# A change to a kernel

A Trainium2 kernel in raw Bass. Each change is traced through the code before it is run; then its result is given, and at the end why.

## The inputs

From the reference program:

~~~python
D_MODEL = 1024
BATCH = 1
SEQ = 512
DEPTH = 2
MEM_LEN = 256
N_MIXERS = 3
HEAD_DIM = 64
N_MIX_HEADS = 12
MIX_WIDTH = N_MIX_HEADS * HEAD_DIM
N_MEM_HEADS = 4
MEM_WIDTH = N_MEM_HEADS * HEAD_DIM
OUT_WIDTH = MIX_WIDTH + MEM_WIDTH
Q_BLOCK = 128
MLA_Q_RANK = 256
MLA_KV_RANK = 128
MLA_NOPE_DIM = 64
MLA_ROPE_DIM = 32
MLA_QK_DIM = MLA_NOPE_DIM + MLA_ROPE_DIM
MLA_V_DIM = 64
ROPE_THETA = 10000.0
MOBA_BLOCK = 256
MOBA_TOPK = 3
D_FF = 2816
CONV_WIDTH = 3
EPS = 1e-6
POS_OFFSET_MAX = 1024
FOX_IN = 3 * MIX_WIDTH + N_MIX_HEADS + MEM_WIDTH
MLA_IN = MLA_Q_RANK + MLA_KV_RANK + MLA_ROPE_DIM + MEM_WIDTH
MOBA_IN = 3 * MIX_WIDTH + MEM_WIDTH
DEPTH_2 = 1
ATTN_WIDTH = D_MODEL // 2
N_Q_HEADS = ATTN_WIDTH // HEAD_DIM
N_KV_HEADS = N_Q_HEADS // 4
Q_PER_KV = N_Q_HEADS // N_KV_HEADS
WINDOW = 128
BLOCK = 128
CONV_CH = D_MODEL // 4
CONV_WIDTH_2 = 31
MEM_WIDTH_2 = D_MODEL // 4
N_MEM_HEADS_2 = MEM_WIDTH_2 // HEAD_DIM
MIX_WIDTH_2 = ATTN_WIDTH + CONV_CH + MEM_WIDTH_2
def setup_inputs(seed=0):
    out = dict(first_inputs(seed))
    for name, value in second_inputs(seed + 1).items():
        if name != "x":
            out[name + "_2"] = value
    return out
def setup_inputs(seed=0):
    import zlib
    import numpy as np
    out = dict(_drawn_inputs(seed))
    spreads = {}
    factors = {'mem_norm': 8.0,
     'mem_q_gain': 8.0,
     'mem_k_gain': 8.0,
     'fox_q_gain': 4.802,
     'fox_k_gain': 4.248,
     'mla_qa_norm': 8.0,
     'mla_kva_norm': 5.012,
     'mla_q_gain': 8.0,
     'mla_k_gain': 8.0,
     'ffn_conv_b': 5.217,
     'g_ffn1_2': 3.58,
     'g_mix_2': 3.976,
     'g_q_2': 8.0,
     'g_k_2': 8.0,
     'sinks_2': 200.0,
     'b_dw_2': 33.816,
     'g_conv_ln_2': 30.685,
     'b_conv_ln_2': 64.0,
     'g_mem_2': 8.0,
     'g_mq_2': 8.0,
     'g_mk_2': 8.0,
     'g_ffn2_2': 3.858}
    for name, (base, spread) in spreads.items():
        noise = np.random.default_rng([zlib.crc32(name.encode()), seed]).standard_normal(out[name].shape)
        drawn = base * np.exp(spread * noise) if base else spread * noise
        out[name] = jnp.asarray(drawn.astype(out[name].dtype))
    for name, factor in factors.items():
        out[name] = (out[name] * factor).astype(out[name].dtype)
    return out
~~~

## The kernel

This version passes the check below. Parts that the changes do not touch are left out, as marked.

~~~python
from contextlib import ExitStack
import numpy as np
from concourse import mybir
F32 = mybir.dt.float32
F32R = mybir.dt.float32r
BF16 = mybir.dt.bfloat16
I32 = mybir.dt.int32
ALU = mybir.AluOpType
ACT = mybir.ActivationFunctionType
AX = mybir.AxisListType.X
T = 512
MEM = 256
D = 1024
KC = D // 128
# ... lines 15 to 29 left out
BLK_ORDER = (0, 1, 2, 3, 4, 5, 6, 7)
# ... lines 31 to 38 left out
def out_parts(first, late):
    return ([(c, first, late) for c in range(OPEN)] + [(c, late, 8) for c in range(OPEN)]
            + [(c, first, 8) for c in range(OPEN, 8)])
def up_cols(what, g):
    return (384 * g, 384 * g + 128, 384 * g + 256, None) if what == "mla_q" else tuple(range(512 * g, 512 * g + 512, 128))
def weight_plan():
    t = []
    def out(name, layer, col, rows=8, row0=0):
# ... lines 47 to 56 left out
    def wide(name, layer, cols, rows=8):
# ... lines 58 to 60 left out
    def opened(name, layer, order, parts):
        for c, n0, n1 in parts:
            for k in order[n0:n1]:
                t.append((name, layer, 128 * k, 128 * c))
    def rows(n0, n1):
        return [(c, n0, n1) for c in range(8)]
# ... lines 67 to 87 left out
    for what, c in BLK_GROUPS:
        if what == "row":
# ... lines 90 to 96 stand in the diff
          ("f2", 8), ("mq0", 1), ("mq1", 1), ("foxq", 1), ("gq2", 1), ("gmq2", 1), ("mlaq", 1),
          ("mk0", 1), ("mk1", 1), ("foxk", 1), ("gk2", 1), ("gmk2", 1), ("mlak", 1), ("qa", 2), ("kva", 1),
          ("bf", 12), ("db", 2), ("lg", 2), ("lb", 2), ("sink", 8), ("fr", 24), ("gr", 32),
          ("dw", 62), ("cw0", 132), ("cb0", 44), ("cw1", 132), ("cb1", 44)]
def param_plan():
    at, n = {}, 0
    for name, k in PARAMS:
        at[name] = n
# ... lines 105 to 107 left out
    def __init__(self, nc, ctx, clock):
        self.nc, self.ctx, self.sems, self.count, self.value = nc, ctx, {}, {}, {}
        self.clock, self.when = clock, {}
    def mark(self, name, key, sem=None):
        sem = sem or name
        if sem not in self.sems:
# ... lines 114 to 120 left out
    def sem(self, name):
        return self.sems[name]
class Once:
    def __init__(self, eng):
        self.eng, self.seen = eng, {}
    def wait_ge(self, sem, value):
        if self.seen.get(sem, 0) < value:
            self.seen[sem] = value
            self.eng.wait_ge(sem, value)
class Local:
    def __init__(self, sem):
        self.sem, self.n = sem, 0
    def up(self):
        self.n += 1
        return 1
class Slots:
    def __init__(self, n, need):
        self.n, self.at, self.of, self.before, self.need = n, -1, {}, {}, need
        self.freed = [[] for _ in range(n)]
    def take(self, key, freed, slot=None):
        if slot is None:
            self.at = (self.at + 1) % self.n
            slot = self.at
        self.need(self.freed[slot])
        self.of[key], self.before[key] = slot, self.freed[slot]
        self.freed[slot] = freed
        return slot
class Step:
    def __init__(self, kind, key, a):
        self.kind, self.key, self.a = kind, key, a
RAISES = {
# ... lines 152 to 158 stand in the diff
    "evac": ("evac.act",),
# ... lines 160 to 169 left out
    "pscore": ("pscore.pe",),
    "pmax": ("pmax.dve",),
    "pexp": ("pexp.act",),
    "pturn": ("pturn.pe",),
    "pcopya": ("pcopy.dve",),
    "pcopyb": ("pcopy.act",),
    "pvals": ("pvals.pe",),
    "psink": ("psink.act",),
    "precip": ("precip.dve",),
    "pbcast": ("pbcast.pe",),
# ... lines 180 to 207 left out
def program(nc, io):
    with ExitStack() as ctx:
        def sb(name, shape, dt=F32):
            return ctx.enter_context(nc.sbuf_tensor(name, shape, dt))
        def sem(name):
            return ctx.enter_context(nc.semaphore(name))
# ... lines 214 to 218 left out
        SEL = CB[0:76, 384:396]
        EPSC = sb("EPSC", [128, 2])
        NSINK = sb("NSINK", [128, 8])
# ... lines 222 to 231 left out
        IDENT, ONES2 = CONST[:, 0:128], CONST[:, 128:130]
# ... lines 233 to 237 left out
        QR = sb("QR", [128, 5, 16])
# ... lines 239 to 263 left out
        PP = [mb(f"PP{i}", [128, T]) for i in range(4)]
        PT = [mb(f"PT{i}", [128, T]) for i in range(2)]
# ... lines 266 to 268 left out
        VP = [mb(f"VP{i}", [128, 4, 256], F32, own) for i in range(2)]
# ... lines 270 to 272 left out
        YQ = [mb(f"YQ{i}", [128, 16, 96], F32, own) for i in range(2)]
        YK = mb("YK", [128, 16, 96], F32, own)
# ... lines 275 to 280 left out
        BQ, BK = wide_pair("BQ", [128, 4, T]), wide_pair("BK", [128, T])
# ... lines 282 to 293 left out
        PAR = sb("PAR", [128, NPAR])
# ... lines 295 to 301 stand in the diff
        lo, hi = slice(0, 64), slice(64, 128)
        def par(name, i=0, rows=slice(0, 128), n=1):
# ... lines 304 to 306 left out
        done = Signals(nc, ctx, now)
        s_par, s_parb, s_const, s_cb, s_tri = (sem(n) for n in ("s_par", "s_parb", "s_const", "s_cb", "s_tri"))
        s_x = [sem(f"s_x{c}") for c in range(KC)]
# ... lines 310 to 312 left out
        v_in, a_in, g_in = Local(sem("s_dve_in")), Local(sem("s_act_in")), Local(sem("s_pool_in"))
# ... lines 314 to 317 left out
        pend, polls, side, credit, pace, inside, order = [], [], [], [0.0], [0.0], [False], [0]
        def after(n, f):
            order[0] += 1
            pend.append((now[0] + n, order[0], f))
        def when(tokens, f, lag=0):
# ... lines 323 to 353 left out
        def idle():
            if not side or not side_step():
                now[0] += 1
                settle()
            assert now[0] < 1e5
# ... lines 359 to 361 left out
        def ready(tokens, lag=3):
            return all(t in done.value and done.when.get(t, 0) <= now[0] - lag for t in tokens)
        def until(tokens, lag=3):
            while not ready(tokens, lag) and (side or pend or polls):
                idle()
        def need(tokens):
            for t in tokens:
                while t not in done.value:
                    due = [x for x in polls if all(y in done.value for y in x[0])]
                    if due:
                        polls.remove(due[0])
                        due[0][2]()
                    elif pend:
                        first_pending()
                    elif side and not inside[0]:
                        side_step()
                    else:
# ... lines 379 to 385 stand in the diff
            for name in RAISES[kind]:
                done.mark(name, key)
# ... lines 388 to 390 left out
        def pick(n, among):
# ... lines 392 to 397 stand in the diff
            wanted[0] = max(wanted[0], n)
            while splits_at[0] <= min(wanted[0], n_units - 1):
# ... lines 400 to 408 left out
            def __init__(self, name, layer, col, rhs, freed, N=T, row0=0, ks=None):
                self.name, self.layer, self.col, self.rhs, self.N, self.row0 = name, layer, col, rhs, N, row0
                self.ks, self.at = ks or range(len(rhs)), 0
                self.g = dense_at[0]
                dense_at[0] += 1
                self.bank = psum.take(("dense", self.g), freed(self.g), pick(1, ring)[0])
                held.add(self.bank)
# ... lines 416 to 443 left out
            def __init__(self, name, layer, cols, parts, outs, banks, freed):
                self.name, self.layer, self.cols, self.parts, self.outs = name, layer, cols, parts, outs
                self.g = dense_at[0]
                dense_at[0] += 1
                self.banks = [("wide", self.g, b) for b in banks]
                for key in self.banks:
                    psum.take(key, freed(self.g), key[2])
# ... lines 451 to 486 left out
        def dense(name, layer, col, rhs, freed, N=T, row0=0):
# ... lines 488 to 493 left out
        class Norm:
            def __init__(self, name, X, gain, N=T, acc=None, free=None, parts=None):
                self.name, self.X, self.gain, self.N, self.free = name, X, gain, N, free
                self.acc = ACC[:, :] if acc is None else acc
                self.parts = parts or (lambda c: (HNh[:, c, :], HNl[:, c, :]))
                self.out, self.got, self.summed = [], [], False
            def part(self, c, free, lag=0):
# ... lines 501 to 505 left out
                if lag:
                    after(lag, low)
                else:
                    low()
            def fed(self, c):
                return ("feed.dve", (self.name, c))
# ... lines 512 to 523 stand in the diff
                        self.part(c, free)
# ... lines 525 to 534 left out
            def scaled(self, g, b):
                self.total()
                step("scale", g, norm=self, bank=b)
        n_att = [0]
        class Pair:
# ... lines 540 to 548 stand in the diff
        def mem_pairs(m, c0, got, R, g):
# ... lines 550 to 557 stand in the diff
                self.id = n_att[0]
                n_att[0] += 1
            def out(self, chunk):
                return (AOH[:, chunk, :], AOL[:, chunk, :], [("pmix.dve", (self.id, chunk))])
            def last(self, n, signal):
                return (signal, (self.id, n, 3))
            def back(self, n, i, d):
                f = 4 * n + i - d
                return (self.id, f // 4, f % 4) if f >= 0 else None
            def score(self, n, i):
# ... lines 568 to 608 stand in the diff
                    need([("precip.dve", jkey)])
                    aux = aux_bank(("pbcast", jkey), [("pspread.act", ckey)])
                    step("pbcast", jkey, S=PSTAT[pstats.of[jkey]], bank=aux)
                    def spread():
                        x = tmp.take(("pmix", ckey), [("pmix.dve", ckey)])
# ... lines 614 to 626 stand in the diff
                free = self.free(job.chunk)
                need(free)
# ... lines 629 to 631 left out
            def run(self):
                scored = turned = None
                flat = [(n, i) for n in range(len(self.jobs)) for i in range(4)]
                for tile in flat + [None, None]:
# ... lines 636 to 644 left out
                    scored, turned = tile, scored
# ... lines 646 to 651 left out
        def row_chunks(name, layer, order, n0, n1, rhs):
# ... lines 653 to 658 stand in the diff
        def projection(name, layer, order, first, late, rhs, norm, att):
            opened = {}
            def fed(d, c):
# ... lines 662 to 668 stand in the diff
                        until([att.last(len(att.jobs) - 1, "pscore.pe")], 0)
                        ring[:] = [0, 1, 2, 3, 4, 5]
                    opened[c] = Group(name, layer, 128 * c, rhs, lambda g, c=c: [("project.dve", (name, layer, c, first))],
                                      ks=order[first:])
                for k in order[n0:n1]:
                    until(rhs[k][2])
                    opened[c].put(1)
# ... lines 676 to 688 stand in the diff
                    cols = ((gate, 128 * c), (up, off + 128 * c))
                    freed = [[("conv.dve", (key, x))] for x in range(2)] if conv else [[("silu.act", key)], [("gated.mul", key)]]
                    opened = [dense(n, layer, col, last.out, f) for (n, col), f in zip(cols, freed)] if first else []
# ... lines 692 to 723 left out
        def wide(norm, name, cols, outs, banks, copies, use, freed=lambda g: [], take=lambda g: (None, []), halves=1, lag=3):
# ... lines 725 to 742 left out
        def up(name, p, parts, copies, take, each):
            g, n0, cols = dense_at[0], tiles_at[0], up_cols(name, p)
            dense_at[0] += 1
            tiles_at[0] += UT * len(parts)
            width, units = 128 * sum(c is not None for c in cols), [n0 // UT + k for k in range(len(parts))]
            for k in range(len(parts)):
                for x, c in enumerate(cols):
                    assert plan[n0 + UT * k + x] == (None if c is None else (name, 0, 128 * k, c))
            split_to(units[-1] + AHEAD)
            for part in parts:
                need(part[2])
            dst, before = take(g)
            def evac(t, bank):
                need(before)
                step("evac", (g, t), copies=copies(dst, t, PS[bank][:, 0:width]), before=before,
                     got=[("dense", (g, t)), ("rnorm.dve", (g_lat, 0))])
                each(g, dst, t)
            for t in range(4):
                bank = pick(1, aux_ring)[0]
                psum.take(("up", g, t), [("evac.act", (g, t))], bank)
                step("up", (g, t), n=n0, parts=parts, t=t, out=PS[bank][:, 0:width])
                done.mark("dense", (g, t), "dense")
                if t == 3:
                    for u in units:
                        done.value["unit", u] = done("dense", (g, t))
                        done.when["unit", u] = now[0]
                    split_to(units[-1] + 1 + AHEAD)
                after(0.3, lambda t=t, bank=bank: evac(t, bank))
                beat(len(parts) * width / T)
            return g
        def take_y(bufs, last):
            def take(g):
                i = ys.take(g, [("qturn.pe", (g, last))])
                return bufs[i], ys.before[g]
            return take
        class Form:
            def __init__(self, squares, roots, scales, rots=()):
                self.squares, self.roots, self.scales, self.rots = squares, roots, scales, rots
# ... lines 781 to 802 left out
        def roots(g, F, h, S, out=None, lag=1.5):
# ... lines 804 to 808 left out
        def unscaled(g, F, got, dsts, h, keep, lag=1.0):
# ... lines 810 to 824 left out
        def heads(g, F, got, dsts, h0=0, h1=None, lags=(2, 2, 3.5, 4, 2.5), S=None):
# ... lines 826 to 843 left out
            def root():
                for h in list(range(len(F.roots)))[part]:
                    roots(g, F, h, S)
                after(lags[2], scale)
# ... lines 848 to 857 left out
        def turn(g, x, got, dst, lag=1):
# ... lines 859 to 889 left out
        norm = Norm("mix0", XT, "mix0", free=[])
# ... lines 891 to 923 left out
        jobs = mem_pairs(0, 0, mq_got, QR[:, 0, :], g_mq0)
# ... lines 925 to 929 left out
        att = Pairs(jobs, fox_free)
# ... lines 931 to 952 left out
        norm = Norm("nf0", XT, "nf0", free=[("dense", g)])
# ... lines 954 to 961 left out
        last, norm = norm, Norm("mix1", XT, "mix1")
# ... lines 963 to 988 left out
        mq_got, (banks, outs) = [("qsplit.dve", (g_mq, c)) for c in range(2)], halved([4, 5])
# ... lines 990 to 999 left out
        jobs = mem_pairs(0, 0, mq_got, QR[:, 1, :], g_mq)
# ... lines 1001 to 1004 left out
        att = Pairs(jobs, mla_free)
# ... lines 1006 to 1058 left out
                def root():
                    roots(g, F, 0, S)
                    after(3, scale)
# ... lines 1062 to 1095 left out
        norm = Norm("nf1", XT, "nf1", free=[att.last(6, "pscore.pe"), ("dense", (gk, 3)), ("dense", g_mq)])
        projection("w_out", 1, OUT_ORDER, 5, 7, rhs, norm, att)
        last, norm = norm, Norm("f1", XT, "f1")
        ffn(1, "ffn_w_up", "ffn_w_up", "ffn_w_down", 1, FF, last, True, 1.0, norm)
        step("tables", 1)
        last, norm = norm, Norm("mix2", XT, "mix2")
# ... lines 1102 to 1151 left out
        def kv_use(g, Y, h):
            if h:
                y = Y.rearrange("p t c -> p (t c)")[:, 0:512].rearrange("p (a d) -> p a d", d=64)
                M = [RT[:, 128 * x:128 * x + 128].rearrange("p (a b) -> p a b", b=16) for x in range(2)]
# ... lines 1156 to 1166 left out
        tiles = [(0, 128, [(0, MCAUS)])] + [(128 * (i - 1), 256, [(0, MPREV), (128, MCAUS)]) for i in range(1, 4)]
        pair_got, mq_got = [[] for _ in range(4)], [[], []]
        jobs = [Pair([(BQ[0][r, n, :], BQ[1][r, n, :]) for r in (lo, hi)], [(BK[0][r, :], BK[1][r, :]) for r in (lo, hi)],
                     VB[:, :, :], tiles, n, pair_got[n], sink=(n, 4 + n), wants=3) for n in range(4)]
# ... lines 1171 to 1180 stand in the diff
        for what, c in BLK_GROUPS:
# ... lines 1182 to 1184 left out
            banks, two = halved([0, 1])
# ... lines 1186 to 1208 left out
            rhs[4 + n] = (AOH[:, 4 + n, :], AOL[:, 4 + n, :], [("lnlow.dve", n)])
# ... lines 1210 to 1216 stand in the diff
            w = Once(pe)
            for s in steps:
# ... lines 1219 to 1223 left out
                    out, n_k = PS[a["bank"]][:, 0:a["N"]], len(a["tiles"])
                    for c, (n, xh, xl, got) in enumerate(a["tiles"]):
# ... lines 1226 to 1274 left out
                    pe.matmul(PS[a["bank"]][:, 0:nm.N], ONES, nm.acc, start=True, stop=True).then_inc(done.sem("total.pe"), 1)
# ... lines 1276 to 1301 left out
                    p.then_inc(done.sem("cum.pe"), 1)
# ... lines 1303 to 1309 stand in the diff
                    if i == 0:
# ... lines 1311 to 1315 left out
                    qs, ks = slice(128 * i, 128 * i + 128), slice(k0, k0 + nk)
# ... lines 1317 to 1328 stand in the diff
                            p = pe.matmul(out[x][:, col:col + 128], IDB, mask, start=False, stop=(m == len(masks) - 1))
# ... lines 1330 to 1341 stand in the diff
                    k0, nk, _ = job.tiles[i]
# ... lines 1343 to 1356 stand in the diff
                        w.wait_ge(*done(*t))
# ... lines 1358 to 1377 left out
        def vector(dve):
            w = Once(dve)
            def stt(*x):
                ins = dve.scalar_tensor_tensor(*x)
                return ins
            for s in steps:
# ... lines 1384 to 1391 left out
                elif k == "plow":
# ... lines 1393 to 1398 left out
                    stt(a["l"], nm.X[:, c, 0:nm.N], par(nm.gain, c), a["h"], ALU.mult,
                        ALU.subtract).then_inc(done.sem("part.dve"), 1)
# ... lines 1401 to 1407 stand in the diff
                        w.wait_ge(*done("feed.dve", (nm.name, c - 1)))
                        dve.tensor_tensor(nm.acc, nm.acc, S[:, 0:nm.N], ALU.add).then_inc(done.sem("feed.dve"), 1)
                elif k == "scale":
# ... lines 1411 to 1413 left out
                    dve.tensor_tensor(ps, ps, nm.acc, ALU.mult).then_inc(done.sem("scale.dve"), 1)
                elif k == "ssum":
# ... lines 1416 to 1418 left out
                    dve.tensor_reduce(a["out"], a["Q"], AX, ALU.add).then_inc(done.sem("ssum.dve"), 1)
# ... lines 1420 to 1444 left out
                    dve.tensor_tensor(a["dst"], a["src"], a["R"], ALU.mult).then_inc(done.sem("tnorm.dve"), 1)
# ... lines 1446 to 1465 left out
                elif k == "cum":
                    r = slice(0, 12)
                    A, B = a["A"][r, :], PS[a["bank"]][r, :]
# ... lines 1469 to 1475 left out
                    stt(A, B, -1.0, c1, ALU.mult, ALU.subtract).then_inc(v_in.sem, v_in.up())
# ... lines 1477 to 1479 left out
                    dve.tensor_copy(CUMB[32:44, :], c2).then_inc(v_in.sem, v_in.up())
                    dve.tensor_tensor(A, A, c2, ALU.subtract).then_inc(v_in.sem, v_in.up())
# ... lines 1482 to 1512 stand in the diff
                        w.wait_ge(*done("pexp.act", a["last"] + (x,)))
                    if a["job"].sink is not None:
                        w.wait_ge(*done("psink.act", key))
                        dve.tensor_tensor(St[:, :, 1, :], St[:, :, 1, :], St[:, :, 2, :],
                                          ALU.add).then_inc(v_in.sem, v_in.up())
                        w.wait_ge(v_in.sem, v_in.n)
                    dve.reciprocal(St[:, :, 3, :], St[:, :, 1, :]).then_inc(done.sem("precip.dve"), 1)
                elif k == "pmul":
                    F = a["F"][:, :]
                    w.wait_ge(*done("pvals.pe", a["last"]))
# ... lines 1523 to 1532 left out
                    dve.tensor_tensor(x, PS[a["bank"]][:, :], x, ALU.add).then_inc(done.sem("project.dve"), 1)
# ... lines 1534 to 1560 left out
                    stt(x, PS[a["bank"]][:, :], a["weight"], x, ALU.mult, ALU.add).then_inc(done.sem("down.dve"), 1)
# ... lines 1562 to 1601 left out
                    dve.tensor_tensor(HX[key][:, 30:30 + T], PS[a["bank"]][:, :], SG[key],
                                      ALU.mult).then_inc(done.sem("glu_b.dve"), 1)
# ... lines 1604 to 1643 left out
        def scalar(act):
# ... lines 1645 to 1647 left out
            for s in steps:
                k, key, a = s.kind, s.key, s.a
                if k == "split":
# ... lines 1651 to 1655 left out
                    act.activation(h[:, :], r[:, :], ACT.Copy).then_inc(done.sem("split.act"), 1)
                elif k == "part":
                    nm, c = a["norm"], a["c"]
                    w.wait_ge(s_par, 16)
                    for t in a["free"]:
                        w.wait_ge(*done(*t))
# ... lines 1662 to 1674 stand in the diff
                    act.activation(nm.acc, PS[a["bank"]][:, 0:nm.N], ACT.Ln, bias=EPSC[:, 0:1],
                                   scale=1.0 / D).then_inc(a_in.sem, a_in.up())
                    w.wait_ge(a_in.sem, a_in.n)
                    act.activation(nm.acc, nm.acc, ACT.Exp, scale=-0.5).then_inc(done.sem("total.act"), 1)
                elif k == "totalc":
                    n = a["norm"].N // 128
                    w.wait_ge(*done("totalc.pe", key))
                    act.activation(a["out"], PS[a["bank"]][:, 0:2 * n].rearrange("p (t x) -> p t x", x=2)[:, :, 0], ACT.Ln,
                                   bias=EPSC[:, 0:1], scale=1.0 / D).then_inc(a_in.sem, a_in.up())
                    w.wait_ge(a_in.sem, a_in.n)
                    act.activation(a["out"], a["out"], ACT.Exp, scale=-0.5).then_inc(done.sem("totalc.act"), 1)
# ... lines 1686 to 1704 left out
                elif k == "qhigh":
# ... lines 1706 to 1709 left out
                    act.activation(a["h"], a["src"], ACT.Copy,
                                   scale=1.0 if a["gain"] is None else a["gain"]).then_inc(done.sem("qsplit.act"), 1)
                elif k == "gate":
# ... lines 1713 to 1716 left out
                    act.activation(L, L, ACT.Exp, scale=-1.0).then_inc(a_in.sem, a_in.up())
# ... lines 1718 to 1735 stand in the diff
                    w.wait_ge(*done("pmix.mul", key))
# ... lines 1737 to 1744 stand in the diff
                    for t in a["before"]:
                        w.wait_ge(*done(*t))
                    w.wait_ge(*done("pbcast.pe", a["jkey"]))
                    act.activation(a["F"][:, :], PS[a["bank"]][:, :], ACT.Copy).then_inc(done.sem("pspread.act"), 1)
                elif k == "conv":
# ... lines 1750 to 1752 left out
                    w.wait_ge(*done("scale.dve", a["g"]))
                    act.activation(CV[cv.of[key]][:, :], PS[a["bank"]][:, :], ACT.Identity,
                                   bias=par(f"cb{a['layer']}", a["idx"]),
# ... lines 1756 to 1762 left out
                elif k == "gated":
                    G = GF[gf.of[key]]
                    if a["conv"]:
                        A = CV[cv.of[key, 0]]
# ... lines 1767 to 1778 left out
                    act.activation(SG[key], PS[a["bank"]][:, :], ACT.Sigmoid).then_inc(done.sem("glu_a.act"), 1)
# ... lines 1780 to 1817 left out
            pool.tensor_scalar(NSINK[:, :], par("sink", 0, n=8), -1.0, None, ALU.mult).then_inc(s_gain, 1)
# ... lines 1819 to 1878 left out
        def sync(sp):
# ... lines 1880 to 1896 left out
            for s in steps:
# ... lines 1898 to 1903 left out
# ... lines 1904 to 1910 stand in the diff
                    sp.dma_start(io["out"][:, key, :], XT[:, key, :]).then_inc(s_out, 16)
            sp.wait_ge(s_out, 16 * KC)
# ... lines 1913 to 1927 left out
    src = {
        "w_mem_kv": f["w_mem_kv"], "w_mem_kv_2": f["w_mem_kv_2"][0],
        "fox": np.concatenate([fox[:, 2304:2316], pad, fox[:, :2304], fox[:, 2316:]], 1),
        "mla": np.concatenate([mla[:, 416:], kr, kr, kr, kr, mla[:, :384]], 1),
        "mla_q": f["mla_w_q_up"][0], "mla_kv": f["mla_w_kv_up"][0],
        "w_out_2": np.concatenate([o2[0:512].reshape(2, 4, 64, D).transpose(1, 0, 2, 3).reshape(512, D), o2[512:]]),
# ... lines 1934 to 1944 left out
    for i, key in enumerate(plan):
# ... lines 1946 to 1950 left out
    def rows(a):
        return np.concatenate([a, np.zeros(128 - a.size, a.dtype)]).reshape(128, 1)
# ... lines 1953 to 1975 left out
    parts = [p[name] for name, _ in PARAMS]
# ... lines 1977 to 2001 left out
    got = r.results[0]["out_x"]
    return np.ascontiguousarray(got.transpose(1, 0, 2).reshape(D, T).T)[None]
~~~

## The check

Each version is built for the chip and then run in the instruction-level simulator with its race detector on. The run must end, and the outputs must be finite and agree with the reference within bounds. A version can fail by a data race, a semaphore race, a deadlock, NaN or inf, wrong values, a read of memory that it has not written, or a refusal by the build. The simulator fills memory that was never written with NaN and refuses most reads of bytes that still belong to an earlier tile.

## Change 1, to the kernel above

~~~diff
--- before.py
+++ after.py
@@ -90,7 +90,7 @@
             out("w_in_2", 0, 128 * c)
         else:
             wide("w_in_2", 0, (c, c + 128))
-    opened("w_out_2", 0, BLK_ORDER, rows(0, 2) + out_parts(2, 7))
+    opened("w_out_2", 0, BLK_ORDER, rows(0, 2) + rows(2, 4) + out_parts(4, 7))
     ffn("w_ffn2_gate_2", "w_ffn2_up_2", "w_ffn2_down_2", 0, 0)
     return t
 PARAMS = [("mix0", 8), ("mix1", 8), ("nf0", 8), ("nf1", 8), ("memn", 8), ("f1", 8), ("mix2", 8), ("memn2", 8),
@@ -152,7 +152,8 @@
     "split": ("split.act", "split.dve"),
     "part": ("part.act",),
     "plow": ("part.dve",),
-    "feed": ("feed.act", "feed.dve"),
+    "square": ("square.act",),
+    "feed": ("feed.dve",),
     "total": ("total.pe", "total.act"),
     "totalc": ("totalc.pe", "totalc.act"),
     "scale": ("scale.dve",),
@@ -295,7 +296,8 @@
         CUMB = sb("CUMB", [128, T], BF16)
         PSTAT = [sb(f"PSTAT{i}", [128, 2, 4, 4]) for i in range(2)]
         GATE = [sb(f"GATE{i}", [128, 4, 12]) for i in range(2)]
-        PS = [ctx.enter_context(nc.psum_tensor(f"PS{i}", [128, T], F32)) for i in range(8)]
+        PSA = ctx.enter_context(nc.psum_tensor("PSA", [128, 8, T], F32))
+        PS = [PSA[:, i, :] for i in range(8)]
         ACCM = [RS[0][:, 0:MEM], RS[0][:, MEM:2 * MEM]]
         TRI = RS[1][:, 0:128]
         CA = [x[:, :] for x in RS]
@@ -379,7 +381,7 @@
                         break
         steps = []
         psum = Slots(8, need)
-        sq, tmp, cv, gf, ys, ss, pstats = (Slots(n, need) for n in (2, 3, 4, 2, 2, 2, 2))
+        sq, tmp, cv, gf, ys, ss, pstats, pp, pt = (Slots(n, need) for n in (2, 3, 4, 2, 2, 2, 2, 4, 2))
         ring, aux_ring, att_ring, held = [0, 1], [7], [2, 3, 4, 5, 7], set()
         def step(kind, key, **a):
             steps.append(Step(kind, key, a))
@@ -392,6 +394,10 @@
             def age(b):
                 return max((done.when.get(t, 0) if t in done.value else 1e9 for t in psum.freed[b]), default=-1)
             return sorted(set(among) - held, key=lambda b: (age(b), b))[:n]
+        def pick_pair(among):
+            order = pick(8, among)
+            pairs = [(b, b + 1) for b in order if b + 1 in order]
+            return min(pairs, key=lambda x: max(order.index(b) for b in x)) if pairs else order[0:2]
         def aux_bank(key, freed):
             return psum.take(key, freed, pick(1, aux_ring)[0])
         def split_to(n):
@@ -512,12 +518,15 @@
             def square(self, c):
                 key = ("feed", self.name, c)
                 sq.take(key, [self.fed(c)])
-                step("feed", (self.name, c), norm=self, c=c, got=self.got[c], sq=key)
+                step("square", (self.name, c), norm=self, c=c, got=self.got[c], sq=key)
+            def add(self, c):
+                step("feed", (self.name, c), norm=self, c=c, sq=("feed", self.name, c))
             def feed(self, c, got):
                 self.got.append(got)
                 if self.free is not None:
                     self.part(c, self.free)
                 self.square(c)
+                self.add(c)
             def finish(self, free):
                 if not self.out:
                     for c in range(KC):
@@ -540,9 +549,9 @@
             def __init__(self, q, k, v, tiles, chunk, got, cum=None, sink=None, lag=3, wants=0):
                 self.q, self.k, self.v, self.tiles, self.chunk, self.got = q, k, v, tiles, chunk, got
                 self.cum, self.sink, self.lag, self.wants = cum, sink, lag, wants
-                self.roots = None
+                self.roots, self.both = None, False
             def scaled_by(self, R, col, got):
-                self.roots = (lambda i, x: R[:, col(i, x):col(i, x) + 1], got)
+                self.roots = (lambda i: R[:, col(i):col(i) + 2], got)
                 return self
             def ready(self):
                 return len(self.got) >= self.wants and ready(self.got, self.lag)
@@ -550,8 +559,19 @@
             return [Pair([(AOH[r, c0 + c, :], AOL[r, c0 + c, :]) for r in (lo, hi)],
                          [(KMH[r, m, c, :], KML[r, m, c, :]) for r in (lo, hi)],
                          VMEM[:, m, :, 128 * c:128 * c + 128], [(0, MEM, [])] * 4, 6 + c, got[c:c + 1] + kv_got[m]).scaled_by(
-                             R, lambda i, x, c=c: 4 * i + 2 * c + x, [("rnorm.dve", (g, h)) for h in range(2)])
+                             R, lambda i, c=c: 4 * i + 2 * c, [("rnorm.dve", (g, h)) for h in range(2)])
                     for c in range(2)]
+        class Tile:
+            def __init__(self, job, i, key, banks):
+                self.nk, self.key, self.banks, self.P, self.PT = job.tiles[i][1], key, banks, [], []
+                self.narrow = self.nk <= 256
+                self.parts = 1 if self.narrow else 2
+                self.joint = self.narrow and banks[1] == banks[0] + 1
+            def of(self, bufs, at, x):
+                return bufs[at[0]][:, 256 * x:256 * x + self.nk] if self.narrow else bufs[at[x]][:, 0:self.nk]
+            def scores(self, xs):
+                a, b = self.banks
+                return PSA[:, a:b + 1, 0:self.nk] if xs == slice(0, 2) else PS[self.banks[xs.start]][:, 0:self.nk]
         class Pairs:
             def __init__(self, jobs, free):
                 self.jobs, self.free, self.at = jobs, free, {}
@@ -568,41 +588,60 @@
                 job, key, jkey = self.jobs[n], (self.id, n, i), (self.id, n)
                 if i == 0:
                     pstats.take(jkey, [("pbcast.pe", jkey)])
-                self.at[key] = banks = pick(2, att_ring)
-                held.update(banks)
-                for x in range(2):
-                    psum.take(("pscore", key, x), [("pexp.act", key + (x,))], banks[x])
-                step("pscore", key, job=job, i=i, banks=banks)
-                S, tokens, turned = PSTAT[pstats.of[jkey]], pstats.before[jkey], self.back(n, i, 2)
+                self.at[key] = t = Tile(job, i, key, pick_pair(att_ring) if job.tiles[i][1] <= 256 else pick(2, att_ring))
+                held.update(t.banks)
+                for x, b in enumerate(t.banks):
+                    psum.take(("pscore", key, x), [("pexp.act", key + (x,))], b)
+                step("pscore", key, job=job, i=i, t=t)
+                S, tokens = PSTAT[pstats.of[jkey]], pstats.before[jkey]
                 def rest():
                     need(job.roots[1] if job.roots else [])
+                    for xs in ((slice(0, 2),) if t.joint else (slice(0, 1), slice(1, 2))):
+                        step("pmax", key + (xs.start,), job=job, i=i, xs=xs, S=S, tile=key, before=tokens, src=t.scores(xs))
+                    free = []
+                    for n_ in range(t.parts):
+                        t.P.append(pp.take(("pp", key, n_), [("pturn.pe", key + (x,)) for x in range(2) if t.narrow or x == n_]))
+                        free += pp.before["pp", key, n_]
                     for x in range(2):
-                        step("pmax", key + (x,), job=job, i=i, x=x, S=S, tile=key, before=tokens, bank=banks[x])
-                    for x in range(2):
-                        step("pexp", key + (x,), job=job, i=i, x=x, S=S, P=PP[2 * (i % 2) + x], before=tokens,
-                             bank=banks[x], turned=[("pturn.pe", turned + (x,))] if turned else [])
+                        step("pexp", key + (x,), job=job, i=i, x=x, S=S, P=t.of(PP, t.P, x), before=tokens, src=t.scores(slice(x, x + 1)),
+                             turned=free, top=("pmax.dve", key + (0 if t.joint else x,)))
                 after(0.4, rest)
                 return 0.4 + 1.4 * job.tiles[i][1] / 512
             def turn(self, n, i):
                 job, key = self.jobs[n], (self.id, n, i)
                 need([("pexp.act", key + (1,))])
-                banks = self.at[key]
+                t = self.at[key]
+                t.copied = [("pcopy.dve", key + (0,)), ("pcopy.act", key + (1,))]
+                if t.narrow:
+                    t.copied = t.copied[0 if i % 2 and not job.both else 1:][:1]
+                for n_, b in enumerate(t.banks[0:t.parts]):
+                    psum.take(("pturn", key, n_), t.copied if t.narrow else [x for x in t.copied if x[1][-1] == n_], b)
                 for x in range(2):
-                    psum.take(("pturn", key, x), [(("pcopy.dve", "pcopy.act")[x], key + (x,))], banks[x])
-                    step("pturn", key + (x,), job=job, i=i, P=PP[2 * (i % 2) + x], bank=banks[x], x=x)
-                held.difference_update(banks)
-                prev = self.back(n, i, 1)
-                free = [("pvals.pe", prev)] if prev else []
+                    step("pturn", key + (x,), job=job, i=i, P=t.of(PP, t.P, x), out=t.of(PS, t.banks, x), x=x,
+                         before=psum.before["pturn", key, x] if x < t.parts else [])
+                held.difference_update(t.banks)
                 def copies():
                     if i == 3:
                         self.recip(n)
-                    for x in range(2):
-                        step(("pcopya", "pcopyb")[x], key + (x,), job=job, i=i, bank=banks[x], PT=PT[x], free=free)
+                    free = []
+                    for n_ in range(t.parts):
+                        t.PT.append(pt.take(("pt", key, n_), [("pvals.pe", key)]))
+                        free += pt.before["pt", key, n_]
+                    if t.narrow:
+                        both = lambda bufs, at: bufs[at[0]][:, :].rearrange("p (x k) -> p x k", x=2)[:, :, 0:t.nk]
+                        signal, at = t.copied[0]
+                        step("pcopya" if signal == "pcopy.dve" else "pcopyb", at, src=both(PS, t.banks), dst=both(PT, t.PT),
+                             free=free, turned=key + (1,))
+                    else:
+                        for x in range(2):
+                            step(("pcopya", "pcopyb")[x], key + (x,), src=t.of(PS, t.banks, x), dst=t.of(PT, t.PT, x), free=free,
+                                 turned=key + (x,))
                 after(0.6, copies)
                 return 0.25 * job.tiles[i][1] / 128
             def values(self, n, i):
                 job, key, jkey, ckey = self.jobs[n], (self.id, n, i), (self.id, n), (self.id, self.jobs[n].chunk)
-                need([("pcopy.act", key + (1,))])
+                t = self.at[key]
+                need(t.copied)
                 if i == 0:
                     psum.take(("pvals", jkey), [("pmix.mul", ckey)], 6)
                 if i == 3:
@@ -614,13 +653,13 @@
                         step("pspread", ckey, jkey=jkey, bank=aux, F=TMP[x], before=tmp.before["pmix", ckey])
                         after(0.4, lambda: self.mix(n))
                     after(0.3, spread)
-                step("pvals", key, job=job, i=i, jkey=jkey)
+                step("pvals", key, job=job, i=i, jkey=jkey, t=t)
                 return 0.3 * job.tiles[i][1] / 128 + (0.8 if i == 3 else 0)
             def recip(self, n):
                 job, jkey = self.jobs[n], (self.id, n)
                 S = PSTAT[pstats.of[jkey]]
                 if job.sink is not None:
-                    step("psink", jkey, job=job, S=S, last=(self.id, n, 3))
+                    step("psink", jkey, job=job, S=S, last=(self.id, n, 3, 0 if self.at[self.id, n, 3].joint else 1))
                 step("precip", jkey, job=job, S=S, last=(self.id, n, 3))
             def mix(self, n):
                 job, key = self.jobs[n], (self.id, self.jobs[n].chunk)
@@ -653,6 +692,8 @@
             for c in range(KC):
                 for k in order[n0:n1]:
                     until(rhs[k][2], 1)
+                while held >= set(ring):
+                    idle()
                 d = Group(name, layer, 128 * c, rhs, lambda g: [("project.dve", (name, layer, c, n0))], ks=order[n0:n1])
                 d.put(n1 - n0)
                 after(0.5, lambda c=c, d=d: added(name, layer, c, n0, d))
@@ -662,7 +703,6 @@
                 added(name, layer, c, first, d)
                 norm.got.append(("project.dve", (name, layer, c, first)))
                 norm.part(c, norm.free, 1.3)
-                after(8, lambda: norm.square(c))
             for c, n0, n1 in out_parts(first, late):
                 if n0 == first:
                     if c == 2:
@@ -676,13 +716,16 @@
                 if n1 == KC:
                     after(0.5, lambda d=opened[c], c=c: fed(d, c))
             until([("part.dve", (norm.name, KC - 1))], 0)
+            for c in range(KC):
+                after(0.5 + 1.3 * c, lambda c=c: norm.square(c))
+                after(1.7 + 1.3 * c, lambda c=c: norm.add(c))
         def ffn(f, gate, up, down, layer, off, last, conv, weight, norm, between=None):
             ring[:], aux_ring[:] = [0, 1, 2, 3, 4], [5, 6]
             pace[0] = 0.0
             for s in range(2):
                 parts = []
                 for q in range(HALF):
-                    if between and (s, q) == (0, 2):
+                    if between and (s, q) == (0, 8):
                         between()
                     c, key = HALF * s + q, (f, s, q)
                     first = (s, q) == (0, 0)
@@ -1171,10 +1214,12 @@
         roots_of = {what: dense_at[0] + n for n, what in enumerate(BLK_GROUPS)}
         for n, j in enumerate(jobs):
             g = roots_of["q", 512 + 256 * (n // 2)]
-            j.scaled_by(QR[:, 3 + n // 2, :], lambda i, x, n=n: 4 * i + 2 * (n % 2) + x, [("rnorm.dve", (g, h)) for h in range(2)])
+            j.scaled_by(QR[:, 3 + n // 2, :], lambda i, n=n: 4 * i + 2 * (n % 2), [("rnorm.dve", (g, h)) for h in range(2)])
         jobs += mem_pairs(1, 6, [], QR[:, 2, :], roots_of["mq", 1280])
         for c, j in enumerate(jobs[4:]):
             j.got, j.wants = mq_got[c], 4
+        for j in jobs:
+            j.both = True
         att = Pairs(jobs, lambda c: [])
         atts.append(att)
         side.append(att.run())
@@ -1210,7 +1255,8 @@
         norm = Norm("f2", XT, "f2", free=[("dense", g)])
         pace[0] = 1.5
         row_chunks("w_out_2", 0, BLK_ORDER, 0, 2, rhs)
-        projection("w_out_2", 0, BLK_ORDER, 2, 7, rhs, norm, att)
+        row_chunks("w_out_2", 0, BLK_ORDER, 2, 4, rhs)
+        projection("w_out_2", 0, BLK_ORDER, 4, 7, rhs, norm, att)
         ffn(3, "w_ffn2_gate_2", "w_ffn2_up_2", "w_ffn2_down_2", 0, 0, norm, False, 0.5, None)
         assert tiles_at[0] == len(plan)
         def tensor(pe):
@@ -1303,7 +1349,8 @@
                 elif k == "pscore":
                     job, i = a["job"], a["i"]
                     k0, nk, masks = job.tiles[i]
-                    out = [PS[b] for b in a["banks"]]
+                    tile = a["t"]
+                    out = [tile.scores(slice(x, x + 1)) for x in range(2)]
                     for x in range(2):
                         for t in psum.before["pscore", key, x]:
                             w.wait_ge(*done(*t))
@@ -1317,12 +1364,12 @@
                     ends = not masks and job.cum is None
                     for n, (qx, kx) in enumerate(((0, 0), (0, 1), (1, 0))):
                         for x in range(2):
-                            p = pe.matmul(out[x][:, 0:nk], job.q[x][qx][:, qs], job.k[x][kx][:, ks], start=(n == 0),
+                            p = pe.matmul(out[x], job.q[x][qx][:, qs], job.k[x][kx][:, ks], start=(n == 0),
                                           stop=(ends and n == 2))
                     for x in range(2):
                         if job.cum is not None:
                             h = job.cum[x]
-                            p = pe.matmul(out[x][:, 0:nk], SEL[:, h:h + 1].broadcast_to([76, 128]), CUMB[0:76, ks],
+                            p = pe.matmul(out[x], SEL[:, h:h + 1].broadcast_to([76, 128]), CUMB[0:76, ks],
                                           start=False, stop=not masks)
                     for m, (col, mask) in enumerate(masks):
                         for x in range(2):
@@ -1330,12 +1377,12 @@
                     p.then_inc(done.sem("pscore.pe"), 1)
                 elif k == "pturn":
                     nb = a["job"].tiles[a["i"]][1] // 128
-                    for t in psum.before["pturn", key[:3], a["x"]]:
+                    for t in a["before"]:
                         w.wait_ge(*done(*t))
                     w.wait_ge(*done("pexp.act", key))
                     for x in range(nb):
                         c = slice(128 * x, 128 * x + 128)
-                        p = pe.transpose(PS[a["bank"]][:, c], a["P"][:, c], IDENT)
+                        p = pe.transpose(a["out"][:, c], a["P"][:, c], IDENT)
                     p.then_inc(done.sem("pturn.pe"), 1)
                 elif k == "pvals":
                     job, i = a["job"], a["i"]
@@ -1343,14 +1390,15 @@
                     if i == 0:
                         for t in psum.before["pvals", a["jkey"]]:
                             w.wait_ge(*done(*t))
-                    w.wait_ge(*done("pcopy.dve", key + (0,)))
-                    w.wait_ge(*done("pcopy.act", key + (1,)))
+                    tile = a["t"]
+                    for t in tile.copied:
+                        w.wait_ge(*done(*t))
                     nb = nk // 128
                     for j in range(nb):
                         for x in range(2):
                             r = slice(64 * x, 64 * x + 64)
                             p = pe.matmul(PS[6][r, 128 * i:128 * i + 128], job.v[:, k0 // 128 + j, r],
-                                          PT[x][:, 128 * j:128 * j + 128], start=(j == 0), stop=(j == nb - 1))
+                                          tile.of(PT, tile.PT, x)[:, 128 * j:128 * j + 128], start=(j == 0), stop=(j == nb - 1))
                     p.then_inc(done.sem("pvals.pe"), 1)
                 elif k == "pbcast":
                     for t in psum.before["pbcast", key]:
@@ -1401,7 +1449,7 @@
                 elif k == "feed":
                     nm, c = a["norm"], a["c"]
                     S = SQ[sq.of[a["sq"]]]
-                    w.wait_ge(*done("feed.act", key))
+                    w.wait_ge(*done("square.act", key))
                     if c == 0:
                         dve.tensor_copy(nm.acc, S[:, 0:nm.N]).then_inc(done.sem("feed.dve"), 1)
                     else:
@@ -1482,31 +1530,30 @@
                     w.wait_ge(v_in.sem, v_in.n)
                     dve.tensor_copy(CUMB[64:76, :], A).then_inc(done.sem("cum.dve"), 1)
                 elif k == "pmax":
-                    St, i, x, nk = a["S"], a["i"], a["x"], a["job"].tiles[a["i"]][1]
                     for t in a["before"]:
                         w.wait_ge(*done(*t))
                     w.wait_ge(*done("pscore.pe", a["tile"]))
-                    top = St[:, x, 0, i:i + 1]
-                    m = dve.tensor_reduce(top, PS[a["bank"]][:, 0:nk], AX, ALU.max, negate=True)
+                    top = a["S"][:, a["xs"], 0, a["i"]]
+                    m = dve.tensor_reduce(top, a["src"], AX, ALU.max, negate=True)
                     if a["job"].roots:
                         root, got = a["job"].roots
                         m.then_inc(v_in.sem, v_in.up())
                         w.wait_ge(v_in.sem, v_in.n)
                         for t in got:
                             w.wait_ge(*done(*t))
+                        m = dve.tensor_tensor(top, top, root(a["i"])[:, a["xs"]], ALU.mult)
                         if a["job"].sink is not None:
-                            h = a["job"].sink[x]
+                            m.then_inc(v_in.sem, v_in.up())
+                            w.wait_ge(v_in.sem, v_in.n)
                             w.wait_ge(s_gain, 6)
-                            m = stt(top, top, root(i, x), NSINK[:, h:h + 1], ALU.mult, ALU.min)
-                        else:
-                            m = dve.tensor_tensor(top, top, root(i, x), ALU.mult)
+                            h = a["job"].sink[0]
+                            m = dve.tensor_tensor(top, top, NSINK[:, h:h + 5:4][:, a["xs"]], ALU.min)
                     m.then_inc(done.sem("pmax.dve"), 1)
                 elif k == "pcopya":
-                    nk = a["job"].tiles[a["i"]][1]
                     for t in a["free"]:
                         w.wait_ge(*done(*t))
-                    w.wait_ge(*done("pturn.pe", key))
-                    dve.tensor_copy(a["PT"][:, 0:nk], PS[a["bank"]][:, 0:nk]).then_inc(done.sem("pcopy.dve"), 1)
+                    w.wait_ge(*done("pturn.pe", a["turned"]))
+                    dve.tensor_copy(a["dst"], a["src"]).then_inc(done.sem("pcopy.dve"), 1)
                 elif k == "precip":
                     St = a["S"]
                     for x in range(2):
@@ -1662,13 +1709,13 @@
                     w.wait_ge(*done(*a["got"]))
                     act.activation(a["h"], nm.X[:, c, 0:nm.N], ACT.Copy,
                                    scale=par(nm.gain, c)).then_inc(done.sem("part.act"), 1)
-                elif k == "feed":
+                elif k == "square":
                     nm, c = a["norm"], a["c"]
                     for t in sq.before[a["sq"]]:
                         w.wait_ge(*done(*t))
                     w.wait_ge(*done(*a["got"]))
                     act.activation(SQ[sq.of[a["sq"]]][:, 0:nm.N], nm.X[:, c, 0:nm.N],
-                                   ACT.Square).then_inc(done.sem("feed.act"), 1)
+                                   ACT.Square).then_inc(done.sem("square.act"), 1)
                 elif k == "total":
                     nm = a["norm"]
                     w.wait_ge(*done("total.pe", key))
@@ -1718,18 +1765,18 @@
                     w.wait_ge(a_in.sem, a_in.n)
                     act.activation(L, L, ACT.Ln, bias=EPSC[:, 1:2]).then_inc(done.sem("gate.act"), 1)
                 elif k == "pexp":
-                    St, i, x, nk = a["S"], a["i"], a["x"], a["job"].tiles[a["i"]][1]
+                    St, i, x, roots = a["S"], a["i"], a["x"], a["job"].roots
                     for t in a["before"] + a["turned"]:
                         w.wait_ge(*done(*t))
-                    w.wait_ge(*done("pmax.dve", key))
-                    act.activation(a["P"][:, 0:nk], PS[a["bank"]][:, 0:nk], ACT.Exp, bias=St[:, x, 0, i:i + 1],
-                                   scale=a["job"].roots[0](i, x) if a["job"].roots else 1.0, accum_out=St[:, x, 1, i:i + 1]).then_inc(done.sem("pexp.act"), 1)
+                    w.wait_ge(*done(*a["top"]))
+                    act.activation(a["P"], a["src"], ACT.Exp, bias=St[:, x, 0, i:i + 1],
+                                   scale=roots[0](i)[:, x:x + 1] if roots else 1.0,
+                                   accum_out=St[:, x, 1, i:i + 1]).then_inc(done.sem("pexp.act"), 1)
                 elif k == "pcopyb":
-                    nk = a["job"].tiles[a["i"]][1]
                     for t in a["free"]:
                         w.wait_ge(*done(*t))
-                    w.wait_ge(*done("pturn.pe", key))
-                    act.activation(a["PT"][:, 0:nk], PS[a["bank"]][:, 0:nk], ACT.Copy).then_inc(done.sem("pcopy.act"), 1)
+                    w.wait_ge(*done("pturn.pe", a["turned"]))
+                    act.activation(a["dst"], a["src"], ACT.Copy).then_inc(done.sem("pcopy.act"), 1)
                 elif k == "pmul":
                     for t in a["free"]:
                         w.wait_ge(*done(*t))
@@ -1737,8 +1784,8 @@
                     act.activation(a["h"], a["F"][:, :], ACT.Copy).then_inc(done.sem("pmix.act"), 1)
                 elif k == "psink":
                     St = a["S"]
+                    w.wait_ge(*done("pmax.dve", a["last"]))
                     for x in range(2):
-                        w.wait_ge(*done("pmax.dve", a["last"] + (x,)))
                         z = act.activation(St[:, x, 2, :], St[:, x, 0, :], ACT.Exp, bias=par("sink", a["job"].sink[x]))
                     z.then_inc(done.sem("psink.act"), 1)
                 elif k == "pspread":
@@ -1904,7 +1951,7 @@
                 elif k == "memload":
                     w.wait_ge(*done("part.act", ("mem0", KC - 1)))
                     w.wait_ge(*done("part.dve", ("mem0", KC - 1)))
-                    w.wait_ge(*done("feed.act", ("mem0", KC - 1)))
+                    w.wait_ge(*done("square.act", ("mem0", KC - 1)))
                     sp.dma_start(MT[:, :, :], io["mem"][1]).then_inc(s_mem[1], 16)
                 elif k == "store":
                     w.wait_ge(*done(*a["got"]))
~~~

### Trace

1. Inventory of the diff, in order.
 - Plan: `w_out_2` becomes `rows(0, 2) + rows(2, 4) + out_parts(4, 7)`.
 - `RAISES`: `feed.act` becomes `square.act` under its own kind.
 - PSUM: eight tensors become one `PSA` [128, 8, 512] with `PS` as views.
 - New `Slots` `pp` (4, over `PP`) and `pt` (2, over `PT`). New `pick_pair` and a `Tile` class.
 - `Norm.square` is split into `square` and `add`.
 - `scaled_by` takes `col(i)` and gives two columns.
 - `score`/`turn`/`values`/`recip`: joint max over two banks; for nk <= 256, one P buffer, one transposed bank and one copy.
 - `row_chunks` gains an idle loop. `projection` delays the squares. `between` moves to `(0, 8)`. `both` is set on the block jobs.
 - Engine code for `pscore`, `pturn`, `pvals`, `feed`, `pmax`, `pcopya`, `pcopyb`, `square`, `pexp`, `psink` and `memload`.

2. Plan against consumption. Tiles per chunk: 2 + 2 + 4 = 8, 64 in all, as before. The program calls `row_chunks(..., 0, 2)`, `row_chunks(..., 2, 4)` and `projection(..., 4, 7)`. `out_parts(4, 7)` gives (c,4,7), then (c,7,8), then (c,4,8), and `projection` iterates over `out_parts(first, late)`. The two orders are equal. The project keys carry n0 = 0, 2, 4, all distinct. The DVE wait of one project on the previous one for the same XT chunk falls in left-out lines.

3. PSUM layout. 8 × 512 × 4 = 16384 bytes per partition, exactly the eight 2 KiB banks. `PSA[:, i, :]` starts at 2048·i, so each matmul output stays inside one bank. The joint max reads `PSA[:, a:b+1, 0:nk]`, two banks in one Vector read; the Trainium skill's advanced-details page says trn2 can read several PSUM banks with one instruction.

4. Does `pick_pair` always deliver two banks? `att_ring` starts as [2,3,4,5,7]. If tile f holds two and f+1 two, `turn(f)` frees two, so f+2 sees three free. From {4,5,7}, (4,5) is chosen; from {3,5,7}, no pair exists and `order[0:2]` is used. Then `joint` is False and the maxima run one per bank. Wide tiles keep `pick(2, ...)`.

5. Joint max shapes. `PSTAT` is [128, 2, 4, 4]. `top = S[:, 0:2, 0, i]` is [128,2]; the source [128,2,nk] reduced over X is [128,2]. `root(i)` is two columns of a 16-wide row, at most 4·3+2 = 14 to 15, in bounds. Sink: `NSINK[:, h:h+5:4]` with h=3 gives columns 3 and 7, matching `sink=(n, 4 + n)`. The old `stt` did mult then min; the new code does mult, a `v_in` increment and wait, then min. The value is the same, and the same-engine read-after-write has its semaphore, which the Trainium skill's Vector page demands.

6. Does every waiter find its max key? Joint emits only `key+(0,)`; `pexp` waits on `key + (0 if t.joint else x,)`. `psink` uses `(id, n, 3, 0 or 1)` by the joint flag of tile 3. In the non-joint case key 1 is the later DVE step on a cumulative semaphore. The key exists in each case.

7. Scores to transposes, narrow tile, banks (2,3). The scores are held with freed `pexp` (0) and (1). `pturn` takes bank 2 only, with before = `pexp.act key+(0,)`. x=0 writes columns 0..nk-1 after that wait. x=1 writes 256..256+nk-1 of bank 2, with before empty. Could x=1 overwrite scores still being read? It follows x=0 on the PE and waits `done("pexp.act", key)` for x=1, while ACT reading scores x=1 is in bank 3. Bank 3 leaves `held` with freed `pexp (1)`, so its next owner waits for ACT; the DVE read came before that through the `pmax` wait. No bank is shared by two engines at once.

8. P buffers. Narrow: one slot, freed by both `pturn` x. Wide: two slots, each freed by its own x. Trip: wide f takes 0,1; f+1 takes 2,3; f+2 takes 0,1, waiting for the pturns of f. `score(f+2)` comes an iteration after `turn(f)`, as `scored, turned = tile, scored` shows. Mixed widths: the last four slots span at least two tiles, so the owner is f-2 or older. `free` collects all parts and `pexp` waits on `a["turned"]`.

9. PT buffers. Narrow f waits on f-2 (or f-1 if that was wide); wide f waits on `pvals` of f-1. Here `copies` fires 0.6 after `turn(f)`, and `run` emits `values(f-1)` before `turn(f)`. Does `need` then fail? For a missing token it drains `polls` and `pend`, then calls `side_step` if not inside, and otherwise meets `else:` followed by `break`. Here `pvals` of f-1 is already marked, so `need` returns at once, and the token in `free` is resolved when the engine code is built. On the machine: copy(f) waits for pvals(f-1), pvals(f-1) waits for copy(f-1), and copy(f-1) precedes copy(f). No cycle.

10. Narrow copy. Source and destination are `"p (x k) -> p x k"` with x=2, sliced 0:nk, so [128,2,nk] on both. It waits `turned=key + (1,)`, the later PE step. `pvals` waits on `tile.copied`: for odd i without `both`, `copied[0:][:1]` is DVE key 0; else `copied[1:][:1]` is ACT key 1. The step kind follows `signal`, so the raised name matches. `pvals` reads `tile.of(PT, tile.PT, x)` at 256·x, where the copy wrote. nk=128 leaves columns 128..255 unwritten and unread. The PT writer may alternate between ACT and DVE, but `pvals` orders the previous writer before the next.

11. Bank release. Narrow bank 2 is freed by `t.copied`. Wide banks filter by `x[1][-1] == n_`, so bank 0 gets DVE and bank 1 ACT, matching the copies.

12. Score slices. `out[x]` is now cut to nk. The block masks at columns 0 and 128 with nk = 128 and 256 end at 128 and 256, inside it.

13. Squares. `sq` has two slots. square(c) is at 0.5+1.3c, add(c) at 1.7+1.3c. square(2) at 3.1 needs add(0), at 1.7: emitted. square(7) at 9.6 needs add(5), at 8.2. ACT waits for `sq.before`, DVE waits for `square.act`. `norm.got` is filled in `fed` for all eight before `until(part.dve, KC-1)` ends. The end-of-projection delay is 10.8 after that point; the old code too left squares pending at 8, so `total` has to gather them. Its lines are left out. Could a later XT write overtake a square? The next XT writes depend on the scaled up-projections, which depend on the total over all feeds.

14. Renames. `memload` and the DVE `feed` now name `square.act`. Both marks exist: `square` raises it, `feed` raises `feed.dve` only. No printed line still asks for `feed.act`.

15. `between` at (0, 8). The conv parameters give 44 chunks, so 22 per side and 11 per half if the ffn covers them in two; q=8 would be reached. What `between` emits, and whether it consumes planned weight tiles, is left out.

16. `row_chunks` loop. `held >= set(ring)` idles until a bank is released; the attention releases in `turn`, Groups elsewhere. It can only spin to the `1e5` assertion if nothing is released, which no printed line shows.

17. Weighing. No printed line breaks an order, shape or key. The riskiest new access is the x=1 transpose written into the first score bank beside the x=0 one; it is closed by `w.wait_ge(*done("pexp.act", key))` with the x=0 waits ahead of it on the PE. The residual risk is the moved `between` and the repeated project on one XT chunk, both behind left-out lines. The forecast is a pass.

Verdict before the run: it passes the check (chance of passing: 80 in 100).

### Result

The version passed the check. It also gave the right result on a Trainium2 chip.

## Why change 1 passed

A near version failed with a data race:

~~~text
PsumBankConflict: PSUM bank conflict (core 0): DVE READ(PSA) and the earlier PE WRITE(PSA) both use PSUM bank 4, partitions 0-31, and nothing orders them: the earlier instruction is PE instruction #338 and engine DVE is only synchronized with PE instructions through #336.
Prior Instruction I-447 :  PE Matmult out=[dt.float32@PSA_set+2432:[[4096, 128], [1, 128]]] in=[dt.float32@CONST_set:[[130, 128], [1, 128]], dt.float32@PP0_set+384:[[512, 128], [1, 128]]] start_tensor_calc=True stop_tensor_calc=True is_transpose=True tile_size=(128, 128) tile_position=(0, 0)  update:S[s_pturn_pe]++1
[cut]
~~~

From that version to this one (the hunks that bear on the fault; 13 others are left out):

~~~diff
--- before.py
+++ after.py
@@ -611,5 +612,7 @@
                 need([("pexp.act", key + (1,))])
                 t = self.at[key]
-                t.copied = [("pcopy.act", key + (1,))] + ([] if job.both and t.narrow else [("pcopy.dve", key + (0,))])
+                t.copied = [("pcopy.dve", key + (0,)), ("pcopy.act", key + (1,))]
+                if t.narrow:
+                    t.copied = t.copied[0 if i % 2 and not job.both else 1:][:1]
                 for n_, b in enumerate(t.banks[0:t.parts]):
                     psum.take(("pturn", key, n_), t.copied if t.narrow else [x for x in t.copied if x[1][-1] == n_], b)
@@ -625,10 +628,13 @@
                         t.PT.append(pt.take(("pt", key, n_), [("pvals.pe", key)]))
                         free += pt.before["pt", key, n_]
-                    if job.both and t.narrow:
+                    if t.narrow:
                         both = lambda bufs, at: bufs[at[0]][:, :].rearrange("p (x k) -> p x k", x=2)[:, :, 0:t.nk]
-                        step("pcopy", key + (1,), src=both(PS, t.banks), dst=both(PT, t.PT), free=free)
+                        signal, at = t.copied[0]
+                        step("pcopya" if signal == "pcopy.dve" else "pcopyb", at, src=both(PS, t.banks), dst=both(PT, t.PT),
+                             free=free, turned=key + (1,))
                     else:
                         for x in range(2):
-                            step(("pcopya", "pcopyb")[x], key + (x,), src=t.of(PS, t.banks, x), dst=t.of(PT, t.PT, x), free=free)
+                            step(("pcopya", "pcopyb")[x], key + (x,), src=t.of(PS, t.banks, x), dst=t.of(PT, t.PT, x), free=free,
+                                 turned=key + (x,))
                 after(0.6, copies)
                 return 0.25 * job.tiles[i][1] / 128
@@ -1541,10 +1548,10 @@
                             w.wait_ge(s_gain, 6)
                             h = a["job"].sink[0]
-                            m = dve.tensor_tensor(top, top, NSINK[:, h:h + 5:4], ALU.min)
+                            m = dve.tensor_tensor(top, top, NSINK[:, h:h + 5:4][:, a["xs"]], ALU.min)
                     m.then_inc(done.sem("pmax.dve"), 1)
                 elif k == "pcopya":
                     for t in a["free"]:
                         w.wait_ge(*done(*t))
-                    w.wait_ge(*done("pturn.pe", key))
+                    w.wait_ge(*done("pturn.pe", a["turned"]))
                     dve.tensor_copy(a["dst"], a["src"]).then_inc(done.sem("pcopy.dve"), 1)
                 elif k == "precip":
~~~

The easiest place to break is the narrow tile, where both transposes land in one PSUM bank. `of` gives x=0 columns from 0 and x=1 columns from 256 of `bufs[at[0]]`. A copy that starts after the x=0 transposes alone would read the bank while PE still writes x=1. Here one copy takes both halves, with `turned=key + (1,)` and `w.wait_ge(*done("pturn.pe", a["turned"]))`, so it starts after the last transpose.

The near version kept two copies for narrow jobs without `both`, and its DVE copy waited on `done("pturn.pe", key)` with key x=0. The message fits: PSA_set+2432 is 4·512 + 384, bank 4 column 384, and PP0_set+384 is the second block of x=1. With two transposes per x, #338 is the last of x=1 and #336 the last of x=0, exactly where DVE's synchronization stops. The reader is likely `pcopya` for x=0; the cut message does not name it.

The rule comes from the message and the PSUM page: two engines on one bank and quadrant collide even on disjoint columns. By that page the near version could also raise the error on a chip, if the two accesses overlap in time (not run).

The shown hunks also add `[:, a["xs"]]` to the `NSINK` operand of the maxima; nothing in the message ties it to this conflict.

The trace in hindsight. The forecast was right. Step 10 decided it: it quotes `turned=key + (1,)` as "the later PE step", the very wait that the near version's DVE copy lacked. Step 17 ranks the right write, x=1 beside x=0 in one bank, but closes it with the `pexp` wait. That wait protects the scores; the near version's fault lay in the reader of the transposed bank, which step 10 closes. The pass settles, for the simulator, the doubts of step 15 about the moved `between`, of step 16 about the idle loop, and of steps 2 and 13 about the project order and `total`. Those rested on left-out lines.

To carry over. When a change packs two producers' outputs into one PSUM bank and quadrant, check that every reader of that bank on another engine is ordered against the last producer too, not just against the one that wrote its own columns.
